# A change to a kernel

A Trainium2 kernel in raw Bass. Each change is traced through the code before it is run; then its result is given, and at the end why.

## The inputs

From the reference program:

~~~python
D_MODEL = 1024
BATCH = 1
SEQ = 256
DEPTH = 2
CHUNK = 64
EPS = 1e-6
ROPE_BASE = 10000.0
RET_HEADS = 4
RET_DIM = 128
RET_VDIM = 128
ATT_HEADS = 8
ATT_DIM = 64
ATT_LEFT_CHUNKS = 8
REL_CLIP = 128
REL_SIZE = CHUNK - 1 + REL_CLIP + 1
SB_HEADS = 16
SB_DIM = 64
SB_BLOCK = 128
N_EXPERTS = 16
N_GROUPS = 4
TOP_K = 2
D_EXPERT = 512
N_EVEN = (DEPTH + 1) // 2
N_ODD = DEPTH // 2
RET_W = RET_HEADS * RET_DIM
RET_VW = RET_HEADS * RET_VDIM
ATT_W = ATT_HEADS * ATT_DIM
EVEN_IN = 2 * RET_W + 2 * RET_VW + 3 * ATT_W
EVEN_MIX = RET_VW + ATT_W
EVEN_SPLITS = (RET_W, 2 * RET_W, 2 * RET_W + RET_VW, 2 * RET_W + 2 * RET_VW,
               2 * RET_W + 2 * RET_VW + ATT_W, 2 * RET_W + 2 * RET_VW + 2 * ATT_W)
SB_W = SB_HEADS * SB_DIM
ODD_IN = 3 * SB_W
HEAD_DIM = 64
ROPE_DIM = HEAD_DIM // 4
ROPE_THETA = 500000.0
Q_BLOCK = 128
FOX_HEADS = D_MODEL // (2 * HEAD_DIM)
NSA_HEADS = D_MODEL // (2 * HEAD_DIM)
NSA_KV_GROUPS = 2
NSA_HPG = NSA_HEADS // NSA_KV_GROUPS
def setup_inputs(seed=0):
    out = dict(first_inputs(seed))
    for name, value in second_inputs(seed + 1).items():
        if name != "x":
            out[name + "_2"] = value
    return out
def setup_inputs(seed=0):
    import zlib
    import numpy as np
    out = dict(_drawn_inputs(seed))
    spreads = {}
    factors = {'att_q_norm_g': 8.0,
     'att_k_norm_g': 3.837,
     'ev_cmp_pos_k_2': 29.431,
     'ev_cmp_pos_v_2': 4.089,
     'od_lambda_2': 8.0,
     'od_subln_g_2': 64.0,
     'att_rel_bias': 3.241}
    for name, (base, spread) in spreads.items():
        noise = np.random.default_rng([zlib.crc32(name.encode()), seed]).standard_normal(out[name].shape)
        drawn = base * np.exp(spread * noise) if base else spread * noise
        out[name] = __import__('jax').numpy.asarray(drawn.astype(out[name].dtype))
    for name, factor in factors.items():
        out[name] = (out[name] * factor).astype(out[name].dtype)
    return out
~~~

## The kernel

This version passes the check below. Parts that the changes do not touch are left out, as marked.

~~~python
import concourse.bass as bass
from concourse import mybir
from contextlib import ExitStack
import numpy as np
F32 = mybir.dt.float32
F32R = mybir.dt.float32r
I32 = mybir.dt.int32
ALU = mybir.AluOpType
ACT = mybir.ActivationFunctionType
AX = mybir.AxisListType
S, D = 256, 1024
TB = S // 128
KD = D // 128
CHUNK = 64
RET_HEADS, RET_DIM = 4, 128
ATT_HEADS = 8
HD = 64
EXPERTS, GROUPS, PER_GROUP, D_EXP = 16, 4, 4, 512
D_FF = 2816
EVEN_IN, ODD_IN, EV_IN, OD_IN = 3584, 3072, 2848, 3072
# ... lines 21 to 26 left out
NEG = -1.0e30
EPS = 1e-6
# ... lines 29 to 35 stand in the diff
EV_ORDER = [3, 4, 5, 0, 1, 2]
class Count:
    def __init__(self, sem, at=0):
        self.sem, self.at, self.n = sem, at, 0
    def up(self):
        self.n += 1
        return self.sem, 1
    def now(self):
        return self.sem, self.at + self.n
class Plan:
    def __init__(self):
        self.tiles, self.chunks, self.turns, self.splits = [], [], {}, []
        self.pe_tiles = self.halves = 0
        self.evac = {"act": 0, "dve": 0}
# ... lines 50 to 52 left out
    def tile(self, user="pe", split=True):
        n = len(self.tiles)
        self.loads[n % RING] += 16
        t = dict(n=n, slot=n % RING, loaded=self.loads[n % RING], user=user, size=TILE)
        if user == "pe":
            t["order"] = self.pe_tiles
            self.pe_tiles += 1
            if split:
                t["split"] = len(self.splits)
                self.splits.append(n)
        else:
            t["order"] = self.others[user]
            self.others[user] += 1
        self.tiles.append(t)
        return n
    def tiles_of(self, count, **kind):
        return [self.tile(**kind) for _ in range(count)]
    def chunk(self, tile, last, evac):
# ... lines 71 to 75 left out
        self.evac[evac] += 1
        self.chunks.append(dict(q=len(self.chunks), tile=tile, ready=ready, evac=evac, done=self.evac[evac]))
# ... lines 78 to 80 left out
        self.n_turns += items
# ... lines 82 to 98 stand in the diff
            group(name, evac, min(512, cols - 512 * j))
    def ada(count):
        for _ in range(count):
            st["ada"].append(p.tiles_of(2, user="ada"))
    def mem():
        st["mem"].append(p.tile(user="mem"))
    def experts(l):
        st[f"moe{l}"] = p.tiles_of(PASSES * PASS_TILES)[0]
    def feed_forward(l):
        st[f"ffn{l}"] = p.tiles_of(3 * FFN_STEPS)[0]
        p.evac["dve"] += 4
    def cross(l):
        t = p.tile()
        st[f"caq{l}"] = (t, [p.chunk(t, i == 1, "act") for i in range(2)])
        t = p.tile()
        st[f"cao{l}"] = (t, [p.chunk(t, i == 3, "dve") for i in range(4)])
    ada(ADA_FIRST)
    for l in range(2):
# ... lines 117 to 132 stand in the diff
    proj("odd_out", D, "dve")
    p.turn("a1h2", KD)
    experts(1)
    for j in EV_ORDER:
        if j == EV_ORDER[-1]:
            st["cmp"] = p.tiles_of(2, split=False)
        group("ev_in", "act", min(512, EV_IN - 512 * j), then=mem if j == EV_ORDER[1] else lambda: None)
# ... lines 140 to 153 left out
def build(nc, a, out):
    plan, st = make_plan()
    tiles, chunks, turns = plan.tiles, plan.chunks, plan.turns
    ctx = ExitStack()
    with ctx:
# ... lines 159 to 175 left out
        GB = sb("row_gains", [128, 3, D])
# ... lines 177 to 180 left out
        CS = sb("constants", [128, a["consts"].shape[1]])
# ... lines 182 to 186 left out
        AG = sb("qk_norm_gains", [128, 3])
# ... lines 188 to 211 left out
        FLAG = sb("overflow_flag", [128, 2], I32)
        FILL = sb("fill", [128, 128], F32R)
        ident, ones = CS[:, 0:128], CS[:, 256:384]
        before = CS[:, 128:256]
        strict = CS[:, 128:512]
        upto = CS[:, 512:640]
        after = CS[:, 640:768]
# ... lines 219 to 235 left out
        ACC = [GB[:, 2, 512 * i:512 * (i + 1)] for i in range(2)]
# ... lines 237 to 252 left out
        ada_used, ada_summed = sem("ada_weights_used"), sem("ada_sums_copied")
        mem_used, mem_taken = sem("mem_weights_used"), sem("mem_keys_values_taken")
        mod_ready = sem("mod_in_psum")
        mod_taken = sem("mod_taken")
# ... lines 257 to 260 left out
        consts_loaded, more_loaded, late_loaded = sem("consts_loaded"), sem("more_loaded"), sem("late_loaded")
# ... lines 262 to 275 left out
        a0_turned, a0_taken = sem("a0_pairs_transposed"), sem("a0_pairs_taken")
        ret_scores, ret_decayed = sem("retention_scores"), sem("retention_decayed")
# ... lines 278 to 286 left out
        scales_ready, gains_loaded, b1_mixed = sem("scales_ready"), sem("gains_loaded"), sem("b1_mixed")
# ... lines 288 to 292 left out
        gates_loaded = sem("gate_biases_loaded")
# ... lines 294 to 329 left out
        def cols(w, lo, n, k0=0, k=KD):
            return w.rearrange("(k p) n -> p k n", p=128)[:, k0:k0 + k, lo:lo + n]
# ... lines 332 to 338 left out
            s = tiles[n]["split"]
# ... lines 340 to 441 left out
        def diff_probs_at(t, i):
            at = (2 * (t % 2) + i) * 384
            return SCRF[:, at:at + 384]
        def diff_turned_at(t):
            return SCRF[:, 1536 + 384 * (t % 2):1920 + 384 * (t % 2)]
        CONSTS, MORE, LATE = 16 * 3, 16 * 8, 16 * 3
        block = ctx.enter_context(nc.Block())
        @block.sync
        def _(eng):
            def free(n, i):
                if n >= RING:
# ... lines 453 to 455 left out
                    elif old["user"] == "pe":
                        eng.wait_ge(weights_used, old["order"] + 1)
                    else:
                        eng.wait_ge({"ada": ada_used, "mem": mem_used}[old["user"]], old["order"] + 1)
            def load_half(n, i, src, k):
                width = src.shape[-1]
                dst = half_of(slot(n), i, k * width).rearrange("p (k n) -> p k n", n=width)
                eng.dma_start(dst, src[:, i * k // 2:(i + 1) * k // 2, :]).then_inc(w_loaded[n % RING][i], 16)
            def load(n, src, k):
                for i in range(2):
                    free(n, i)
                    load_half(n, i, src, k)
            def group(ts, w, lo, width=512):
# ... lines 469 to 489 stand in the diff
                loaded_mems[0] += 1
            def stream(name, w, n):
                for j, (ts, _) in enumerate(st[name]):
                    group(ts, w, 512 * j, min(512, n - 512 * j))
            mats = {"g": "exp_w_gate", "u": "exp_w_up", "d": "exp_w_down"}
            def expert_source(l, kind, group, e, half):
                w = a[mats[kind]][l].rearrange("(g e) (k p) n -> g e p k n", e=PER_GROUP, p=128)
                steps = 2 if kind == "d" else 4
                return w[group, e, :, half * steps:(half + 1) * steps, :]
            def expert_slot(ap, kind):
                return ap.rearrange("p (k n) -> p k n", k=2 if kind == "d" else 4)
            def experts(l):
                base = st[f"moe{l}"]
                first_split = tiles[base]["split"]
                for n in range(base - RING, base):
                    if "split" in tiles[n]:
                        eng.wait_ge(split_ready, 2 * tiles[n]["split"] + 2)
                    else:
                        eng.wait_ge({"ada": ada_used, "mem": mem_used}[tiles[n]["user"]], tiles[n]["order"] + 1)
                with eng.Fori(0, PASSES) as g:
                    for i, (kind, e) in enumerate(PASS_ORDER):
                        for half in range(2):
                            n = base + 2 * i + half
                            src = expert_source(l, kind, g, e, half)
# ... lines 514 to 516 left out
            def overflow(l):
                base = st[f"moe{l}"]
                eng.wait_ge(plan_ready, 2 * l + 1)
                over = eng.value_load(FLAG[0:1, 0:1], min_val=0, max_val=1)
                group = eng.value_load(FLAG[0:1, 1:2], min_val=0, max_val=GROUPS - 1)
                with eng.If(over == 1):
                    eng.wait_ge(split_ready, 2 * (tiles[base + PASSES * PASS_TILES + SPLITS - 1]["split"] + 1))
                    for i, (kind, e) in enumerate(PASS_ORDER):
                        for half in range(2):
                            n = 2 * i + half
                            if n >= RING:
                                eng.wait_ge(ovf[l]["used"], n - RING + 1)
                            eng.dma_start(expert_slot(slot(n), kind), expert_source(l, kind, group, e, half))\
                                .then_inc(ovf_loaded[l][n % RING], 16)
                    eng.wait_ge(ovf[l]["used"], PASS_TILES)
            def feed_forward(l):
# ... lines 533 to 540 left out
                first_split = tiles[base]["split"]
                with eng.Fori(0, (FFN_STEPS - 1) // 2) as it:
                    for j in range(6):
                        n = base + 2 + j
                        src, k = source(j % 3, it * 2 + 1 + j // 3)
                        for x in range(2):
                            eng.wait_ge(split_ready, 2 * (first_split + 2 + j - RING) + x + 1 + it * 12)
                            load_half(n, x, src, k)
                load(base + 3 * FFN_STEPS - 1, down[FFN_STEPS - 1], 2)
            def cross(l):
                load(st[f"caq{l}"][0], cols(a["ca_wq_2"][l], 0, 256), KD)
# ... lines 552 to 572 stand in the diff
            mem()
            stream("odd_out", a["odd_w_out"][0], D)
            experts(1)
            for j, (ts, _) in enumerate(st["ev_in"]):
                lo = 512 * EV_ORDER[j]
                width = min(512, EV_IN - lo)
                if j == 5:
                    for i, w in enumerate(("ev_cmp_w1_k_2", "ev_cmp_w1_v_2")):
# ... lines 581 to 601 left out
        def _(eng):
# ... lines 603 to 610 left out
                eng.wait_ge(split_ready, 2 * (tiles[n]["split"] + 1))
            def products(dst, steps, start=True, stop=True, fresh=None, **kw):
                for i, ((lh, ll), (rh, rl)) in enumerate(steps):
                    if fresh is not None:
                        fresh(i)
                    first, last = start and i == 0, stop and i == len(steps) - 1
# ... lines 617 to 641 left out
            def turns_taken(name):
                first, items = turns[name]
                for e in range(2):
                    eng.wait_ge(turn_taken[e], (first + items) // 2)
            def bank_free(q):
                if q >= 4:
                    eng.wait_ge(copied[chunks[q - 4]["evac"]], chunks[q - 4]["done"])
# ... lines 649 to 684 left out
            def chunk(q, steps, fresh=None):
                bank_free(q)
                finish_chunk(products(B[4 + q % 4][:, 0:steps[0][1][0].shape[-1]], steps, fresh=fresh), q)
            def group(ts, qs, n, fresh, halfway=None):
                for i, t in enumerate(ts):
                    if i and halfway is not None:
                        halfway()
                    split(t)
                    wh, wl = [ap.rearrange("p (k n) -> p k n", k=4) for ap in
                              (high(tiles[t]["split"])[:, 0:4 * n], low(tiles[t]["split"])[:, 0:4 * n])]
                    for tb, q in enumerate(qs):
                        if i == 0:
                            bank_free(q)
                        wait = None if fresh is None or tb else lambda k: fresh(4 * i + k)
                        mm = products(B[4 + q % 4][:, 0:n], [(tokens(4 * i + k, tb), (wh[:, k, :], wl[:, k, :]))
                                                             for k in range(4)], start=i == 0, stop=i == 1, fresh=wait)
                        if i == 1:
                            finish_chunk(mm, q)
                    if i == 0:
                        mm.then_inc(*used.up())
            def project(name, width=lambda j: 512, between=lambda j: None, fresh=None, halfway=lambda j: None):
                for j, (ts, qs) in enumerate(st[name]):
                    group(ts, qs, width(j), None if j else fresh, lambda: halfway(j))
                    between(j)
            def ada_part(j, i, bank):
                t = st["ada"][j][i]
                loaded(t)
                w = slot(t).rearrange("p (k n) -> p k n", k=4)
                for k in range(4):
                    mm = eng.matmul(B[bank][32 * k:32 * (k + 1), :], CF[:, 4 * i + k:4 * i + k + 1].to_broadcast([128, 32]),
                                    w[:, k, :], start=i == 0, stop=i == 1, skip_group_check=True)
                mm.then_inc(ada_used, 1)
            def ada_parts(j, bank):
                for i in range(2):
                    ada_part(j, i, bank)
            def modulate(j, bank, after=0, at=0):
                acc, bank = ACC[j % 2], B[bank]
                eng.wait_ge(ada_summed, j + 1)
                if after:
                    eng.wait_ge(mod_taken, after)
                if (j % 12) // 2 in (2, 5):
                    mm = eng.matmul(bank[:, :], one_in_32.to_broadcast([128, 128]), acc, start=True, stop=True)
                else:
                    for i in range(4):
                        mm = eng.matmul(bank[:, at + i:at + i + 1], acc[:, i * 128:(i + 1) * 128], one_in_32,
                                        start=True, stop=True)
                mm.then_inc(mod_ready, 1)
# ... lines 732 to 751 left out
            def attention(pairs, between=lambda t: None, first=lambda t: None):
                n, u0, o0 = len(pairs.items), pairs.first, pairs.first_out
                nb = len(pairs.out_banks)
                for t in range(n + 2):
                    if t < n:
# ... lines 757 to 760 left out
                        for tb in range(TB):
                            last = len(heads[0]["scores"][tb]) - 1
# ... lines 763 to 949 left out
            def experts(l):
# ... lines 951 to 959 left out
                eng.wait_ge(mod_taken, 16 + 8 * l)
                first_split = tiles[base]["split"]
# ... lines 962 to 972 left out
                with eng.If(over == 1):
# ... lines 974 to 978 left out
                    eng.wait_ge(ovf[l]["y_high"], 1)
# ... lines 980 to 995 stand in the diff
            turn_normed("a0h1")
            P0 = pview(EVEN_IN)
            def turn_a0(x, at):
                if x >= 2:
                    eng.wait_ge(a0_taken, x - 1)
# ... lines 1001 to 1005 left out
            def retention_scores(h):
                b, kT, qT = B[(2, 3, 0, 1)[h]], QK[:, 4 + h, :], QK[:, h, :]
                eng.matmul(b[:, 0:256], kT[:, 0:128], qT, start=True, stop=True)
# ... lines 1009 to 1040 stand in the diff
                        retention_scores(h)
            project("even_in", fresh=by_pair, between=in_even, halfway=within_even)
# ... lines 1043 to 1054 stand in the diff
                        for tb in range(TB):
                            at = S * (k % 2) + 128 * tb
                            block, by = of_normed(k, tb)
                            mm = eng.transpose(B[2 + k // 2][:, at:at + 128], block, by)
                        if k % 2:
# ... lines 1060 to 1075 stand in the diff
            experts(0)
            eng.wait_ge(moe["multiplied"], 2)
            mem_steps(16, 5)
# ... lines 1079 to 1092 stand in the diff
            eng.wait_ge(copied["act"], chunks[st["odd_in"][-1][1][-1]]["done"])
            stay_busy(0, 4)
            turn("a1qk", lambda i, tb: P1[:, tb, i * 128:(i + 1) * 128])
            turns_taken("a1qk")
# ... lines 1097 to 1108 left out
            for t in range(STICKS + 2):
# ... lines 1110 to 1134 left out
                if t in (1, 3, 5, 7):
                    if t > 1:
                        eng.wait_ge(mod_taken, 20 + t // 2)
# ... lines 1138 to 1141 left out
            eng.wait_ge(mod_taken, 24)
# ... lines 1143 to 1243 left out
            def feed_forward(l):
# ... lines 1245 to 1247 left out
                s0, f0 = tiles[base]["split"], FFN_STEPS * l
# ... lines 1249 to 1259 left out
                def down(wait, n, s, first, last):
# ... lines 1261 to 1283 left out
                end = base + 3 * FFN_STEPS - 1
# ... lines 1285 to 1296 left out
            project("od_in", fresh=features_of_x(busy=0), halfway=within_od,
                    between=lambda j: None if j else eng.wait_ge(mem_taken, 4))
# ... lines 1299 to 1310 left out
        def _(eng):
# ... lines 1312 to 1317 left out
            for dst, src in ((CS[:, :], a["consts"]), (GM[:, :, :], a["gains_fm"]), (ABF[:, :, :], a["ada_b_fm"])):
                eng.dma_start(dst, src).then_inc(consts_loaded, 16)
            eng.dma_start(X[:, :, :], a["x"].rearrange("b (t p) d -> p (b t) d", p=128)).then_inc(x_loaded, 16)
            at_split, parts = [0], [0]
            def splits(end):
                while at_split[0] < end:
                    s = at_split[0]
                    at_split[0] += 1
                    t = tiles[plan.splits[s]]
                    for i in range(2):
                        eng.wait_ge(w_loaded[t["slot"]][i], t["loaded"])
                        if s >= SPLITS and i == 0:
                            eng.wait_ge(weights_used, tiles[plan.splits[s - SPLITS]]["order"] + 1)
                        eng.activation(half_of(high(s), i, t["size"]), half_of(slot(t["n"]), i, t["size"]), ACT.Copy)\
                           .then_inc(high_ready, 1)
# ... lines 1333 to 1360 left out
            def take_chunks(qs, dst):
                for i, q in enumerate(qs):
                    c = chunks[q]
                    if c["evac"] == "act":
# ... lines 1365 to 1373 stand in the diff
            sq, warmed = [0], [0]
# ... lines 1375 to 1377 left out
            def square(dst, src, at):
                sq[0] += 1
                eng.activation(dst, src, ACT.Square, accum_out=SS[:, at:at + 1]).then_inc(squares, 1)
            def take_root(src, width, count):
# ... lines 1382 to 1436 left out
                    splits(tiles[ts[1]]["split"] + 3)
# ... lines 1438 to 1590 left out
                return HT[:, i, :]
# ... lines 1592 to 1597 stand in the diff
                eng.activation((MK if kind == "k" else MV)[l].rearrange("p a n -> p (a n)"), B[bank][:, :], ACT.Copy)\
# ... lines 1599 to 1608 left out
            eng.wait_ge(consts_loaded, CONSTS)
# ... lines 1610 to 1612 left out
            for tb in range(TB):
# ... lines 1614 to 1620 stand in the diff
            end = tiles[st["even_in"][-1][0][1]]["split"] + 1
            def take_a0(x, gain=1.0):
                eng.wait_ge(a0_turned, x + 1)
                eng.activation(QK[:, 2 * x:2 * x + 2, :].rearrange("p k n -> p (k n)"), B[x % 2][:, :], ACT.Copy, scale=gain)\
# ... lines 1625 to 1631 stand in the diff
                    eng.wait_ge(by_name[chunks[q]["ready"][0]], chunks[q]["ready"][1])
# ... lines 1633 to 1648 left out
            eng.wait_ge(ret_squared, TB * RET_HEADS)
            take_root(VAR, 8, RET_DIM)
            def in_a0(t):
                if t == 1:
                    for i in range(2):
                        features[0] += 2
# ... lines 1655 to 1663 stand in the diff
            take_turned("a0h2", feature, lambda i: (SCL[:, 1, i:i + 1], MOD[:, 0, 24 + i:25 + i]))
            experts(0)
            norm_x(2)
            eng.wait_ge(scales_ready, 3)
            take_turned("a1h1", feature, lambda i: (SCL[:, 2, i:i + 1], MOD[:, 1, i:i + 1]), True)
# ... lines 1669 to 1675 stand in the diff
                if t < STICKS:
# ... lines 1677 to 1696 left out
            eng.wait_ge(scales_ready, 4)
# ... lines 1698 to 1704 left out
            for j, (ts, qs) in enumerate(st["ev_in"]):
                lo = 512 * EV_ORDER[j]
# ... lines 1707 to 1738 left out
                s = tiles[st[f"caq{l}"][0]]["split"]
# ... lines 1740 to 1746 left out
            def feed_forward(l):
                take_features(KD, lambda k: GM[:, 6 + 3 * l, k:k + 1], 4)
                splits(tiles[st[f"caq{l}"][0]]["split"] + 5)
# ... lines 1750 to 1787 left out
                end = tiles[st[f"ffn{l}"] + 3 * FFN_STEPS - 1]["order"] + 1
# ... lines 1789 to 1814 left out
        def _(eng):
# ... lines 1816 to 1829 left out
            def splits(end):
                while at_split[0] < end:
                    s = at_split[0]
                    at_split[0] += 1
                    n = plan.splits[s]
                    for i in range(2):
                        eng.wait_ge(high_ready, 2 * s + i + 1)
                        low_half(s, n, i, tiles[n]["size"])
# ... lines 1838 to 1881 left out
            def project(name, end=len(plan.splits), between=lambda j: None, before=lambda j: None):
                for j, (ts, _) in enumerate(st[name]):
                    before(j)
                    splits(min(end, tiles[ts[1]]["split"] + 3))
                    between(j)
            def add_projected(name, gate, end=len(plan.splits)):
                for j, (ts, qs) in enumerate(st[name]):
                    splits(min(end, tiles[ts[1]]["split"] + 3))
                    for tb, q in enumerate(qs):
# ... lines 1891 to 1893 left out
                        V(tmp, B[4 + q % 4][:, :], GB[:, gate, j * 512:(j + 1) * 512], ALU.mult).then_inc(copied["dve"], 1)
# ... lines 1895 to 1919 left out
            def add_normed(gain, places, done, new=True):
                seen = set()
                for i, (bank, h, tb) in enumerate(places):
# ... lines 1923 to 1927 left out
                    V(NB[:, tb, to], B[bank][:, :], GB[:, gain, to], ALU.mult).then_inc(taken, 1)
# ... lines 1929 to 1955 left out
                splits(tiles[st[name][1][0][1]]["split"] + 3)
# ... lines 1957 to 1967 left out
            def attention(pairs, ahead=(), between=lambda t: None):
                n, u0, o0 = len(pairs.items), pairs.first, pairs.first_out
                for t in range(n + 3):
# ... lines 1971 to 1995 left out
                    if 1 <= t <= n:
# ... lines 1997 to 2000 left out
                        eng.tensor_copy(pairs.turned(t - 1, 1), B[5][:, 0:pairs.width]).then_inc(probs_copied[1], 1)
# ... lines 2002 to 2041 left out
            def copy_ada(j, bank):
                eng.wait_ge(ada_used, 2 * (j + 1))
                eng.tensor_copy(ACC[j % 2], B[bank][:, :]).then_inc(ada_summed, 1)
            ada_taken = [0]
            def ada_take(j, bank, at=0):
                l, i = j // 12, j % 12
                if j == 16:
                    eng.wait_ge(gates_loaded, 16)
                eng.wait_ge(mod_ready, j + 1)
                bank, to = B[bank], MOD[:, l, 4 * i:4 * i + 4]
                ada_taken[0] += 1
                if i // 2 in (2, 5):
                    g = GB[:, int(i // 2 == 5), (i % 2) * 512:(i % 2 + 1) * 512]
                    V(g, bank[:, :], g, ALU.add).then_inc(mod_taken, 1)
                else:
                    V(to, bank[:, at:at + 4], ABF[:, l, 4 * i:4 * i + 4], ALU.add).then_inc(mod_taken, 1)
                if i in (3, 9):
                    n = 2 * l + i // 6
                    eng.wait_ge(mod_taken, ada_taken[0])
                    at = 8 + 24 * (i // 6)
                    eng.scalar_tensor_tensor(out=SCL[:, n, :], in0=MOD[:, l, at:at + 8], scalar=1.0, in1=GM[:, n, :],
                                             op0=ALU.add, op1=ALU.mult).then_inc(scales_ready, 1)
# ... lines 2064 to 2237 left out
            def experts(l):
# ... lines 2239 to 2243 left out
                splits(first["split"] + SPLITS)
                route(l)
                take_gathered(5 * l, l, 1)
# ... lines 2247 to 2254 stand in the diff
                        t = tiles[first["n"] + i]
# ... lines 2256 to 2273 left out
            eng.wait_ge(consts_loaded, CONSTS)
            eng.tensor_copy(FILL[:, :], ones).then_inc(fill_ready, 1)
            take_turned("mem0", lambda i: MEM_HT[0][:, i, :], lambda i: (GM[:, 10, i:i + 1], None))
            copy_ada(1, 5)
            ada_take(0, 6)
# ... lines 2279 to 2282 left out
            copy_ada(2, 4)
            ada_take(1, 7)
# ... lines 2285 to 2299 stand in the diff
                    tmp = [NB[:, i // 2, (i % 2) * 512:(i % 2 + 1) * 512].rearrange("p (h n) -> p h n", h=8) for i in range(4)]
# ... lines 2301 to 2312 left out
                if j == 4:
                    root(32)
                    eng.wait_ge(copied["act"], chunks[st["even_in"][3][1][1]]["done"])
                    for tb in range(TB):
                        q = P0[:, tb, 2048:3072].rearrange("p (h n) -> p h n", h=16)
# ... lines 2318 to 2330 stand in the diff
                    eng.wait_ge(copied["act"], chunks[st["even_in"][-1][1][-1]]["done"])
                    for h in range(RET_HEADS):
# ... lines 2333 to 2338 left out
                if t == 1:
                    for i in range(2):
                        parts[0] += 2
# ... lines 2342 to 2354 stand in the diff
            take_turned("a1h1", feature, lambda i: (SCL[:, 2, i:i + 1], MOD[:, 1, i:i + 1]), True)
            def in_odd(j):
                if 2 <= j <= ADA_ODD + 1:
                    ada_take(14 + j, 3)
            eng.tensor_scalar(minus_upto, before, 1.0, None, ALU.subtract).then_inc(*vec.up())
            eng.tensor_scalar(minus_ones, ones, -1.0, None, ALU.mult).then_inc(*vec.up())
            eng.tensor_copy(stick_ident, ident).then_inc(*vec.up())
# ... lines 2362 to 2369 stand in the diff
                    eng.wait_ge(stick_high, t - 2)
# ... lines 2371 to 2431 left out
            def in_ev(j):
# ... lines 2433 to 2442 left out
                if j == 2:
# ... lines 2444 to 2447 left out
                    for tb in range(TB):
                        for i in range(4):
                            at = (2312, 2568)[i // 2] + HD * (i % 2)
                            eng.tensor_copy(KD4[:, tb, i, :].rearrange("p (r n) -> p r n", r=2),
                                            wide(P2[:, tb, at:at + HD].unsqueeze(1), 128, 2, HD)).then_inc(*vec.up())
# ... lines 2453 to 2462 left out
                if j == 4:
                    eng.wait_ge(cmp_pe, 1)
                    for i in range(2):
                        src = B[i][:, 0:256].rearrange("p (g c a) -> p a g c", g=2, a=8)
                        for hi in range(2):
                            dst = XS[i][:, 8 * hi:8 * hi + 8, 0:30].rearrange("p a (g c) -> p a g c", g=2)
                            eng.tensor_copy(dst, src[:, :, :, hi:hi + CMP_N]).then_inc(*vec.up())
# ... lines 2470 to 2495 left out
            def in_b0(t):
                if t == 0:
                    eng.wait_ge(cmp_pe, 4)
                    for g in range(2):
                        V(VB[:, 256 * g:256 * (g + 1)].rearrange("p (n d) -> p n d", n=4),
                          wide(B[6][:, 64 * g:64 * (g + 1)].unsqueeze(1), 128, 4, HD),
                          wide(block_mask[:, 4 * g:4 * g + 4].unsqueeze(2), 128, 4, HD), ALU.mult).then_inc(*vec.up())
# ... lines 2503 to 2540 left out
                s = tiles[st[f"caq{l}"][0]]["split"]
# ... lines 2542 to 2548 left out
                splits(tiles[st[f"caq{l}"][0]]["split"] + 5)
# ... lines 2550 to 2589 left out
            for i in range(2):
                V(SCR[:, i, 0:HD], lp[:, 2 * i, :], lp[:, 2 * i + 1, :], ALU.mult).then_inc(*vec.up())
# ... lines 2592 to 2596 left out
            def in_od(j):
                if j == 1:
# ... lines 2599 to 2603 left out
                    eng.tensor_scalar(AG[:, 2:3], AG[:, 2:3], 1.0 - lam_init, None, ALU.mult).then_inc(*vec.up())
# ... lines 2605 to 2627 left out
            low_parts(KD, lambda k: AG[:, 2:3])
            add_normed_project("od_out", 0)
            cross(1)
# ... lines 2631 to 2642 stand in the diff
            for at in (CHUNK, 256 + CHUNK):
# ... lines 2644 to 2646 left out
            eng.dma_start(GB[:, 0:2, :], a["gate_bias"][2:4].partition_broadcast(128)).then_inc(gates_loaded, 16)
            eng.wait_ge(x_ready, 8)
            for dst, src in ((possel[0:8], a["possel"]), (possel[64:72], a["possel"]),
                             (negsel[0:8], a["negsel"]), (negsel[64:72], a["negsel"])):
                eng.dma_start(dst, src).then_inc(aux_loaded, 16)
# ... lines 2652 to 2720 left out
    at = np.clip(np.arange(S)[:, None] - np.arange(S)[None, :], -(CHUNK - 1), 128) + CHUNK - 1
# ... lines 2722 to 2738 left out
~~~

## The check

Each version is built for the chip and then run in the instruction-level simulator with its race detector on. The run must end, and the outputs must be finite and agree with the reference within bounds. A version can fail by a data race, a semaphore race, a deadlock, NaN or inf, wrong values, a read of memory that it has not written, or a refusal by the build. The simulator fills memory that was never written with NaN and refuses most reads of bytes that still belong to an earlier tile. The race detector takes semaphore waits and drains, with what follows from them, as order. Queue order serves between TensorE's matmuls and transposes, except in the row-tile case below; on another engine it does not order a compute instruction's write after an earlier compute instruction's read, whatever the distance. It also counts as data races, when nothing orders them, two engines on one PSUM bank and 32-partition quadrant, reads included; two matmuls from different row tiles of one tiling mode into one bank and quadrant; and two Pool instructions in which different Q7 cores both read or both write the same 16 partitions, the cores being counted from each operand's start partition. A wait on an engine's compute instruction covers its earlier compute instructions. Most reads of SBUF or PSUM bytes last written under another tensor's name are refused, padding included.

## Change 1, to the kernel above

~~~diff
--- before.py
+++ after.py
@@ -29,7 +29,7 @@
 FFN_STEP = 256
 FFN_STEPS = D_FF // FFN_STEP
 PASSES = GROUPS
-ADA_FIRST, ADA_EVEN, ADA_A0, ADA_OUT, ADA_ODD, ADA_A1 = 4, 5, 5, 2, 4, 4
+ADA_FIRST, ADA_EVEN, ADA_A0, ADA_OUT, ADA_ODD, ADA_A1 = 4, 6, 4, 2, 4, 4
 MEM_ORDER = [("k", 0), ("v", 0), ("v", 1), ("k", 1)]
 EVEN_ORDER = [0, 1, 4, 5, 2, 6, 3]
 PASS_TILES = 6 * PER_GROUP
@@ -82,17 +82,13 @@
 def make_plan():
     p = Plan()
     st = {"ada": [], "mem": []}
-    def group(name, evac, width=512, with_ada=False, then=lambda: None):
-        ts, chunk = [], []
+    def group(name, evac, width=512, then=lambda: None):
+        ts = []
         for i in range(2):
             ts.append(p.tile())
             p.tiles[ts[i]]["size"] = 4 * width
             if i == 0:
                 then()
-            if with_ada:
-                chunk.append(p.tile(user="ada"))
-        if with_ada:
-            st["ada"].append(chunk)
         st.setdefault(name, []).append((ts, [p.chunk(ts[1], tb == 1, evac) for tb in range(TB)]))
     def proj(name, cols, evac):
         for j in range(-(-cols // 512)):
@@ -117,16 +113,19 @@
         p.turn(f"mem{l}", KD)
     p.turn("a0h1", KD)
     for j in range(7):
-        group("even_in", "act", with_ada=1 <= j <= ADA_EVEN)
+        ada(1 <= j <= ADA_EVEN)
+        group("even_in", "act")
     ada(ADA_A0)
     for j in range(2):
-        group("even_out", "dve", with_ada=j == 1)
+        ada(j)
+        group("even_out", "dve")
     ada(ADA_OUT - 1)
     p.turn("a0h2", KD)
     experts(0)
     p.turn("a1h1", KD)
     for j in range(6):
-        group("odd_in", "act", with_ada=1 <= j <= ADA_ODD, then=mem if j == 1 else lambda: None)
+        ada(2 <= j <= ADA_ODD + 1)
+        group("odd_in", "act", then=mem if j == 1 else lambda: None)
     p.turn("a1qk", 16)
     ada(ADA_A1)
     mem()
@@ -469,21 +468,11 @@
                 for i, n in enumerate(ts):
                     load(n, cols(w, lo, width, 4 * i, 4), 4)
             loaded_chunks, loaded_mems = [0], [0]
-            def ada_source(i):
-                j = loaded_chunks[0]
-                return cols(a["ada_w"][j // 12], 512 * (j % 12), 512, 4 * i, 4)
             def ada(count=1):
                 for _ in range(count):
-                    for i, n in enumerate(st["ada"][loaded_chunks[0]]):
-                        load(n, ada_source(i), 4)
+                    j = loaded_chunks[0]
                     loaded_chunks[0] += 1
-            def group_with_ada(ts, w, lo, between=lambda: None):
-                for i, n in enumerate(ts):
-                    load(n, cols(w, lo, 512, 4 * i, 4), 4)
-                    if i == 0:
-                        between()
-                    load(st["ada"][loaded_chunks[0]][i], ada_source(i), 4)
-                loaded_chunks[0] += 1
+                    group(st["ada"][j], a["ada_w"][j // 12], 512 * (j % 12))
             def mem():
                 kind, l = MEM_ORDER[loaded_mems[0]]
                 load(st["mem"][loaded_mems[0]], cols(a[{"k": "ca_wk_2", "v": "ca_wv_2"}[kind]][l], 0, MEM_W), KD)
@@ -552,21 +541,21 @@
                 load(st[f"cao{l}"][0], cols(a["ca_wo_2"][l], 0, D, 0, 2), 2)
             ada(ADA_FIRST)
             for j in range(7):
-                load_group = group_with_ada if 1 <= j <= ADA_EVEN else group
-                load_group(st["even_in"][j][0], a["even_w_in"][0], 512 * EVEN_ORDER[j])
+                ada(1 <= j <= ADA_EVEN)
+                group(st["even_in"][j][0], a["even_w_in"][0], 512 * EVEN_ORDER[j])
             ada(ADA_A0)
-            group(st["even_out"][0][0], a["even_w_out"][0], 0)
-            group_with_ada(st["even_out"][1][0], a["even_w_out"][0], 512)
+            for j in range(2):
+                ada(j)
+                group(st["even_out"][j][0], a["even_w_out"][0], 512 * j)
             ada(ADA_OUT - 1)
             experts(0)
-            def overflow_and_mem():
-                overflow(0)
-                mem()
             for j in range(6):
+                ada(2 <= j <= ADA_ODD + 1)
                 if j == 1:
-                    group_with_ada(st["odd_in"][j][0], a["odd_w_in"][0], 512 * j, overflow_and_mem)
-                elif j <= ADA_ODD and j:
-                    group_with_ada(st["odd_in"][j][0], a["odd_w_in"][0], 512 * j)
+                    load(st["odd_in"][1][0][0], cols(a["odd_w_in"][0], 512, 512, 0, 4), 4)
+                    overflow(0)
+                    mem()
+                    load(st["odd_in"][1][0][1], cols(a["odd_w_in"][0], 512, 512, 4, 4), 4)
                 else:
                     group(st["odd_in"][j][0], a["odd_w_in"][0], 512 * j)
             ada(ADA_A1)
@@ -980,16 +969,17 @@
                     scatter(ovf[l], 1, [(PASSES, 0)])
                     eng.wait_ge(ovf[l]["added"], 4)
             eng.wait_ge(c_ready, 1)
+            ada_parts(0, 4)
             eng.wait_ge(consts_loaded, CONSTS)
-            ada_parts(0, 4)
             turn_normed("mem0")
             ada_parts(1, 5)
             modulate(0, 6)
             turn("mem1", lambda i, tb: NB[:, tb, i * 128:(i + 1) * 128])
             ada_parts(2, 4)
             modulate(1, 7)
-            ada_parts(3, 5)
+            ada_part(3, 0, 5)
             modulate(2, 6, 1)
+            ada_part(3, 1, 5)
             modulate(3, 7, 2)
             eng.wait_ge(mod_taken, 4)
             eng.wait_ge(fill_ready, 1)
@@ -1009,32 +999,37 @@
                 eng.matmul(b[:, 256:384], kT[:, 128:256], qT[:, 128:256], start=True, stop=True)\
                     .then_inc(ret_scores, 1)
             def retention_values(h):
-                eng.wait_ge(ret_decayed, (3, 4, 4, 4)[h])
+                eng.wait_ge(ret_decayed, (1, 2, 3, 4)[h])
+                if h == 2:
+                    eng.wait_ge(ret_decayed, 4)
                 at = 256 * (h % 2)
                 b, s_, v = B[2 + h // 2], SCR[:, h, :], (lambda jb: P0[:, jb, 1024 + 128 * h:1152 + 128 * h])
                 eng.matmul(b[:, at:at + 128], s_[:, 0:128], v(0), start=True, stop=True)
                 eng.matmul(b[:, at + 128:at + 256], s_[:, 128:256], v(0), start=True, stop=False)
                 eng.matmul(b[:, at + 128:at + 256], s_[:, 256:384], v(1), start=False, stop=True).then_inc(ret_values, 1)
             def in_even(j):
-                if 1 <= j <= ADA_EVEN:
-                    ada_part(3 + j, 1, 2)
+                if j <= ADA_EVEN - 2:
+                    modulate(4 + j, 3, 4 + j)
                 if j == 3:
                     eng.wait_ge(a0_rotated, 1)
                     for x in range(4):
                         turn_a0(x, 256 * x)
                 if j == 5:
                     eng.wait_ge(a0_normed, 1)
+                    modulate(9, 3, 9, 400)
                     for x in range(4):
                         turn_a0(4 + x, 2048 + 256 * x)
-                if j == 6:
-                    eng.wait_ge(mod_taken, 4 + ADA_EVEN)
+                    eng.wait_ge(a0_taken, 4)
                     for h in range(2):
                         retention_scores(h)
             def within_even(j):
-                if 2 <= j <= ADA_EVEN + 1:
-                    modulate(2 + j, 3, 2 + j)
-                if 1 <= j <= ADA_EVEN:
-                    ada_part(3 + j, 0, 2)
+                if j == 0:
+                    turns_taken("a0h1")
+                if j <= ADA_EVEN - 2:
+                    ada_parts(4 + j, 2)
+                if j == 5:
+                    eng.wait_ge(a0_taken, 4)
+                    ada_parts(9, 0)
                 if j == 6:
                     eng.wait_ge(a0_taken, 8)
                     for h in range(2, RET_HEADS):
@@ -1043,12 +1038,12 @@
             for h in range(RET_HEADS):
                 retention_values(h)
             eng.wait_ge(copied["act"], chunks[st["even_in"][5][1][1]]["done"])
-            ada_parts(9, 6)
+            ada_parts(10, 6)
             def in_a0(t):
-                if t <= 4:
-                    modulate(9 + t, 7, 9 + t)
-                if t < 4:
-                    ada_parts(10 + t, 6)
+                if t <= 3:
+                    modulate(10 + t, 7, 10 + t)
+                if t < 3:
+                    ada_parts(11 + t, 6)
                 if t == 1:
                     eng.wait_ge(a0_mixed, 1)
                     for k in range(RET_HEADS):
@@ -1060,16 +1055,14 @@
                             mm.then_inc(feature_turned, 2)
                     features_wait(RET_HEADS)
             attention(Pairs("a0", P0), in_a0)
+            ada_parts(14, 0)
             eng.wait_ge(mod_taken, 14)
             eng.wait_ge(out_split, PAIR_OUTS["a0"])
             eo = [q for _, qs in st["even_out"] for q in qs]
-            def in_out(j):
-                if j:
-                    ada_part(14, 1, 0)
-            project("even_out", halfway=lambda j: ada_part(14, 0, 0) if j else None, between=in_out)
+            project("even_out", between=lambda j: None if j else modulate(14, 1))
             eng.wait_ge(copied["dve"], chunks[eo[1]]["done"])
             ada_parts(15, 6)
-            modulate(14, 7, at=256)
+            eng.wait_ge(mod_taken, 15)
             turn_normed("a0h2")
             turns_taken("a0h2")
             modulate(15, 7, at=260)
@@ -1079,14 +1072,12 @@
             turn_normed("a1h1", (2, 2, 2, 2))
             def in_odd(j):
                 if 1 <= j <= ADA_ODD:
-                    ada_part(15 + j, 1, 2)
+                    modulate(15 + j, 3, 15 + j)
             def within_odd(j):
                 if j == 0:
                     eng.wait_ge(mem_taken, 1)
-                if 2 <= j <= ADA_ODD + 1:
-                    modulate(14 + j, 3, 14 + j)
                 if 1 <= j <= ADA_ODD:
-                    ada_part(15 + j, 0, 2)
+                    ada_parts(15 + j, 2)
             project("odd_in", fresh=by_pair, between=in_odd, halfway=within_odd)
             eng.wait_ge(mod_taken, 20)
             P1 = pview(ODD_IN)
@@ -1365,9 +1356,12 @@
                         eng.wait_ge(by_name[c["ready"][0]], c["ready"][1])
                         o = dst(i)
                         eng.activation(o, B[4 + q % 4][:, 0:o.shape[-1]], ACT.Copy).then_inc(copied["act"], 1)
-            def take_project(name, dst, end=len(plan.splits), first=lambda j: None, then=lambda j: None):
+            def take_project(name, dst, end=len(plan.splits), first=lambda j: None, then=lambda j: None,
+                             before=lambda j, end: None):
                 for j, (ts, qs) in enumerate(st[name]):
-                    splits(min(end, tiles[ts[1]]["split"] + 3))
+                    last = min(end, tiles[ts[1]]["split"] + 3)
+                    before(j, last)
+                    splits(last)
                     first(j)
                     take_chunks(qs, lambda i: dst(j, i))
                     then(j)
@@ -1592,6 +1586,10 @@
             def copy_ada(j, bank):
                 eng.wait_ge(ada_used, 2 * (j + 1))
                 eng.activation(ACC[j % 2], B[bank][:, :], ACT.Copy).then_inc(ada_summed, 1)
+            def splits_and_ada(end, j, bank):
+                splits(end - 1)
+                copy_ada(j, bank)
+                splits(end)
             def take_mem(m, bank):
                 kind, l = MEM_ORDER[m]
                 eng.wait_ge(mem_used, m + 1)
@@ -1614,7 +1612,7 @@
                 square(PR[:, tb * D:(tb + 1) * D], X[:, tb, :], tb)
             eng.wait_ge(squares, sq[0])
             take_root(SS, TB, D)
-            splits(tiles[st["even_in"][0][0][0]]["split"] + 2)
+            splits(tiles[st["even_in"][0][0][0]]["split"] + 1)
             eng.wait_ge(scales_ready, 1)
             take_turned("a0h1", feature, lambda i: (SCL[:, 0, i:i + 1], MOD[:, 0, i:i + 1]), True)
             P0 = pview(EVEN_IN)
@@ -1625,7 +1623,10 @@
                     .then_inc(a0_taken, 1)
             for j, (ts, qs) in enumerate(st["even_in"]):
                 at = 512 * EVEN_ORDER[j]
-                splits(min(end, tiles[ts[1]]["split"] + 3))
+                last = min(end, tiles[ts[1]]["split"] + 3)
+                if j < ADA_EVEN:
+                    splits_and_ada(last, 4 + j, 0 if j == 5 else 2)
+                splits(last)
                 if j == 4:
                     root(32, HD)
                 for tb, q in enumerate(qs):
@@ -1655,9 +1656,12 @@
                         eng.wait_ge(feature_turned, features[0])
                         eng.activation(HH[:, 2 * i:2 * i + 2, :].rearrange("p k n -> p (k n)"), B[2 + i][:, :], ACT.Copy)\
                             .then_inc(features_high, 2)
+                if t < 3:
+                    copy_ada(11 + t, 6)
+            copy_ada(10, 6)
             attention(Pairs("a0", P0), AHEAD["a0"], in_a0)
+            copy_ada(14, 0)
             take_project("even_out", None, tiles[st["even_out"][-1][0][1]]["split"] + 1)
-            copy_ada(14, 0)
             norm_x(1)
             copy_ada(15, 6)
             eng.wait_ge(scales_ready, 2)
@@ -1669,7 +1673,8 @@
             take_mem(0, 5)
             P1 = pview(ODD_IN)
             take_project("odd_in", lambda j, tb: P1[:, tb, j * 512:(j + 1) * 512],
-                         tiles[st["odd_in"][-1][0][1]]["split"] + 1)
+                         tiles[st["odd_in"][-1][0][1]]["split"] + 1,
+                         before=lambda j, last: splits_and_ada(last, 15 + j, 2) if 1 <= j <= ADA_ODD else None)
             take_turned("a1qk", lambda i: QK[:, i, :], lambda i: (HD ** -0.5, None) if i < 8 else None)
             eng.preload_act_table_set("natural_log_exp_and_others")
             for t in range(STICKS + 3):
@@ -2247,8 +2252,7 @@
                 low_gathered(5 * l)
                 copy_back(5 * l, 0)
                 if l == 0:
-                    for j in (14, 15):
-                        ada_take(j, 7, 256 + 4 * (j - 14))
+                    ada_take(15, 7, 260)
                 eng.wait_ge(backs_copied, 5 * l + 1)
                 with eng.Fori(0, PASSES) as p:
                     def low_at(i):
@@ -2285,15 +2289,14 @@
             copy_ada(3, 5)
             ada_take(2, 6)
             ada_take(3, 7)
-            splits(tiles[st["even_in"][0][0][0]]["split"] + 2)
+            splits(tiles[st["even_in"][0][0][0]]["split"] + 1)
             eng.wait_ge(scales_ready, 1)
             take_turned("a0h1", feature, lambda i: (SCL[:, 0, i:i + 1], MOD[:, 0, i:i + 1]), True)
-            eng.wait_ge(more_loaded, MORE)
-            eng.tensor_scalar(AG[:, 0:1], AG[:, 0:1], HD ** -0.5, None, ALU.mult).then_inc(*vec.up())
             P0 = pview(EVEN_IN)
             def in_even(j):
-                if 2 <= j <= ADA_EVEN + 1:
-                    ada_take(2 + j, 3)
+                if j == 3:
+                    eng.wait_ge(more_loaded, MORE)
+                    eng.tensor_scalar(AG[:, 0:1], AG[:, 0:1], HD ** -0.5, None, ALU.mult).then_inc(*vec.up())
                 if j == 2:
                     eng.wait_ge(copied["act"], chunks[st["even_in"][1][1][1]]["done"])
                     eng.wait_ge(late_loaded, LATE)
@@ -2318,13 +2321,12 @@
                         ins = V(q, q, wide(RSD[:, 16 * tb:16 * tb + 16].unsqueeze(2), 128, 16, HD), ALU.mult)
                     ins.then_inc(a0_normed, 1)
             project("even_in", tiles[st["even_in"][-1][0][1]]["split"] + 1, in_even,
-                    lambda j: copy_ada(2 + j, 2) if 2 <= j <= ADA_EVEN + 1 else None)
+                    lambda j: ada_take(3 + j, 3, 400 if j == ADA_EVEN else 0) if 1 <= j <= ADA_EVEN else None)
             eng.wait_ge(more_loaded, MORE)
-            for i, h in enumerate((2, 3, 0, 1)):
-                eng.wait_ge(ret_scores, i + 1)
+            for h in range(RET_HEADS):
+                eng.wait_ge(ret_scores, h + 1)
                 V(SCR[:, h, :], B[(2, 3, 0, 1)[h]][:, 0:384], SCR[:, h, :], ALU.mult).then_inc(ret_decayed, 1)
             eng.wait_ge(bias_masked, 1)
-            copy_ada(9, 6)
             def in_a0(t):
                 if t == 0:
                     root(8)
@@ -2342,13 +2344,12 @@
                         eng.wait_ge(features_high, parts[0])
                         hl, hh = [ap[:, 2 * i:2 * i + 2, :].rearrange("p k n -> p (k n)") for ap in (HL, HH)]
                         V(hl, B[2 + i][:, :], hh.bitcast(F32), ALU.subtract).then_inc(features_split, 2)
-                if t < 4:
-                    copy_ada(10 + t, 6)
-                if t <= 4:
-                    ada_take(9 + t, 7)
+                if t <= 3:
+                    ada_take(10 + t, 7)
             attention(Pairs("a0", P0), AHEAD["a0"], in_a0)
             add_projected("even_out", 0, tiles[st["even_out"][-1][0][1]]["split"] + 1)
             norm_x()
+            ada_take(14, 1)
             take_turned("a0h2", feature, lambda i: (SCL[:, 1, i:i + 1], MOD[:, 0, 24 + i:25 + i]))
             experts(0)
             norm_x()
@@ -2362,8 +2363,7 @@
             eng.tensor_scalar(stick_mask, strict, 1.0, 2.0 ** 100, ALU.subtract, ALU.mult).then_inc(*vec.up())
             settle()
             eng.memset(FINI[:, :], 0.0).then_inc(stick_consts, 1)
-            project("odd_in", tiles[st["odd_in"][-1][0][1]]["split"] + 1, in_odd,
-                    lambda j: copy_ada(14 + j, 2) if 2 <= j <= ADA_ODD + 1 else None)
+            project("odd_in", tiles[st["odd_in"][-1][0][1]]["split"] + 1, before=in_odd)
             take_turned("a1qk", lambda i: QK[:, i, :], lambda i: (HD ** -0.5, None) if i < 8 else None)
             for t in range(STICKS + 3):
                 if t >= 3:
@@ -2631,12 +2631,12 @@
             feed_forward(1)
         @block.gpsimd
         def _(eng):
+            eng.wait_ge(scales_ready, 1)
             for dst, src in ((AG[:, :], a["qk_gains"]), (GB[:, 0:2, :], a["gate_bias"][0:2].partition_broadcast(128)),
                              (RW[:, :, :], cols(a["router_w"], 0, 16)), (RB[:, :], a["router_b"].partition_broadcast(128)),
                              (POS[:, :, :], a["cmp_pos"]), (W2[:, :], a["cmp_w2"]), (PI[:, :], a["positions_fm"]),
                              (FB[:, :], a["fox_bias"].partition_broadcast(128))):
                 eng.dma_start(dst, src).then_inc(more_loaded, 16)
-            eng.wait_ge(scales_ready, 1)
             for dst, src in ((bias, a["rel_bias"]), (EARLY, a["early"]), (SCR[:, 0:RET_HEADS, :], a["decay"])):
                 eng.dma_start(dst, src).then_inc(late_loaded, 16)
             eng.wait_ge(late_loaded, LATE)
~~~

### Trace

1. The diff, in order.
- Plan constants: ADA_EVEN 5→6, ADA_A0 5→4.
- `group`: ada tiles no longer interleave. `ada(cond)` now places both tiles of a chunk before a group.
- Sync: `ada`, the even_in/even_out/odd_in loads and the overflow and mem order follow that.
- TensorE prologue: ada chunk 0 precedes the `consts_loaded` wait, and chunk 3 is split around modulate(2).
- Retention: new `ret_decayed` counts, and score/value order on B0–B3.
- `in_even`/`within_even`: ada on B2 (chunk 9 on B0), modulate on B3, chunk 9 at column 400; `mod_taken` wait removed.
- a0, even_out, odd_in on TensorE: chunks shift by one, with 14 on B0/B1.
- ScalarE: takes over `copy_ada` for chunks 4 to 13 and 16 to 19; `splits_and_ada`.
- VectorE: `ada_take` moves to `before`, and the `more_loaded` wait moves into `in_even` j == 3.
- GpSimd: `scales_ready` wait moves ahead of the eight MORE DMAs.

2. Tile order, plan against sync. Plan: ada(4), then for j=0 a group, for j=1..6 two ada tiles then the group, ada(4), ada(0), group, ada(1), group, ada(1). Chunks: 4+6+4+1+1 = 16. Sync runs the same sequence. odd_in: ada at j=2..5, four chunks (16..19), plus 4 for A1. With j == 1 the plan puts mem after the first tile; sync loads tile, overflow, mem, tile. These agree.

3. Prologue. Does `ada_parts(0, 4)` need constants? It reads CF after `c_ready` and the slot after `loaded(t)`; `one_in_32` first appears in modulate(0), after the wait. Bank 5 for `ada_part(3, 0, 5)`: modulate(1) waited `ada_summed` 2, so the copy out of B5 is done. That closes it.

4. ACC reuse by ScalarE. Chunk 6 writes ACC[0], read by modulate(4). copy_ada(6) waits `ada_used` 14, raised by a matmul after modulate(4) on TensorE, and that engine's matmuls complete in program order. Chunk 9 behaves likewise: its ada matmuls follow modulate(8), and modulate(7) precedes that. Chunk 4 against VectorE's chunk 2 copy: modulate(2) waited `ada_summed` 3 before. Bank 2: ada_parts(5) follows modulate(4), which waited `ada_summed` 5. Ordered.

5. GpSimd and gate biases. `GB[:, 0:2, :]` is filled by one of eight DMAs counted on `more_loaded` (128). They are now issued only after `scales_ready` ≥ 1, raised by VectorE in `ada_take(3, 7)` (i == 3). So no VectorE instruction up to that point can be behind them.

6. Who touches GB row 0 first? `ada_take(4, 3)` has l=0, i=4, i // 2 == 2, so it runs `g = GB[:, 0, 0:512]` and `V(g, bank[:, :], g, ALU.add)`: a read and a write of DMA-loaded bytes. Its waits are `mod_ready` 5; the `gates_loaded` wait is only for j == 16. It now runs from the `before` lambda at j = 1 (3 + j = 4).

7. Does a `more_loaded` wait come earlier? The old code had `eng.wait_ge(more_loaded, MORE)` before the project call. The new one stands in `in_even` under `j == 3`. `project` runs before(0), splits, between(0), before(1)=ada_take(4), splits, between(1), before(2)=ada_take(5), between(2), before(3)=ada_take(6), splits, between(3). So chunks 4 and 5, exactly the ones of layer 0 that add into GB row 0, both precede the wait. The `late_loaded` wait in `in_even` j == 2 comes after ada_take(4) and (5) as well.

8. Could the order arrive through another engine? `mod_ready` 5 comes from modulate(4, 3, 4), which waits `ada_summed` 5 and `mod_taken` 4. `ada_summed` 5 comes from ScalarE's `copy_ada(4, 2)` at j=0, which waits `ada_used` 10, from matmuls on CF and the ring slots. The ring waits on splits and uses. None of the printed waits is on `more_loaded`. `take_turned("a0h1")` bodies are partly left out, but they are the generic feature copy. The DMA write to GB row 0 and the VectorE read-add-write are therefore unordered. The Trainium skill's DMA page says only the full completion count means that all data has landed; nothing waits for it here. If the DMA came second, it would even erase the modulated gate.

9. Bank 3 around chunk 9. `in_even(5)` on TensorE: `modulate(9, 3, 9, 400)`, turns 4..7 into B0/B1 with `a0_taken` waits up to 6, `a0_taken` 4, then `retention_scores(0)` in B2 and (1) in B3 columns 0:384. VectorE reads B3 columns 400:404 in `ada_take(9, 3, 400)` at before(6). Is `mod_taken` 10 awaited? The old `mod_taken` wait before the scores is removed, and printed `a0_taken` increments are ScalarE's, after `a0_turned`. Disjoint columns do not help: the skill's PSUM page has two engines colliding by bank and quadrant whatever the columns. On the printed lines this is a second unordered pair; part of ScalarE's loop is left out.

10. Retention values. VectorE decays h=0..3 from B2, B3, B0, B1. values(0) writes B2 after count 1, values(1) B2 after 2, values(2) B3 after 4. Each bank has been read before it is written. Scores are issued 0,1 in `in_even(5)`, then 2,3 in `within_even(6)`, matching the new loop order.

11. Chunk 9 in B0. ada_parts(9, 0) follows `a0_taken` 4; modulate(9) waits `ada_summed` 10 before turn 4 overwrites B0. Closed.

12. Chunk 14: `modulate(14, 1)` fills B1 and `eng.wait_ge(mod_taken, 15)` precedes `turn_normed("a0h2")`. VectorE's `ada_take(14, 1)` follows `norm_x()`, whose root depends on no later turn in the printed lines, so no cycle shows.

13. Chunks 16..19: modulate(15+j) waits `mod_taken` 15+j; ada_take(14+j) at before(j), j=2..5, takes 16..19. The counts match.

14. Weighing. The GB race is met first, at even_in j=1, and no printed wait closes it on any schedule. The B3 conflict follows at j=5/6. Whether loaded bytes happen to arrive in time does not alter the missing order, which the race detector works from. A data race is the forecast.

Verdict before the run: it fails with a data race (chance of passing: 4 in 100).

### Result

The version failed with a data race.

~~~text
RaceCondition: Single-core race (core 0)
READ(row_gains) without proper synchronization with prior op WRITE(row_gains) that updates more_loaded to 32, but this READ only waited on more_loaded >= 0. The prior op is SDMA packets on SWDGE queue 0 (qPoolDynamic) engines 0,1,2,3,4,5,6,7,8,9,10,11,12,13,14,15 (#1 on engine 0).
Prior Instruction I-13632 :  PL DMACopy out=[dt.float32@row_gains_set:[[3072, 128], [1, 2048]]] in=[dt.float32@in_gate_bias_set:[[0, 128], [1, 2048]]] queue=qPoolDynamic mode=Copy oob_is_err=True cce_op=AluOpType.bypass single_packet=False ant_dge_precooked=False  update:S[more_loaded]+=16
Current Instruction I-10809 : DVE TensorTensor wait:S[mod_in_psum]>=5 out=[dt.float32@row_gains_set:[[3072, 128], [1, 512]]] in=[dt.float32@banks_set+1536:[[4096, 128], [1, 512]], dt.float32@row_gains_set:[[3072, 128], [1, 512]]] op=AluOpType.add  update:S[mod_taken]++1
~~~

## Trying a fix

Steps 5 to 8 found it: `READ(row_gains)` is `ada_take(4, 3)`, held only by `mod_in_psum` 5, while the `gate_bias` DMA, second of eight, takes `more_loaded` to 32. A full-count wait is needed before `before(1)`. Step 9's missing `mod_taken` 10 ahead of the scores in B3 is mended too.

~~~diff
--- before.py
+++ after.py
@@ -1021,4 +1021,5 @@
                         turn_a0(4 + x, 2048 + 256 * x)
                     eng.wait_ge(a0_taken, 4)
+                    eng.wait_ge(mod_taken, ADA_EVEN + 4)
                     for h in range(2):
                         retention_scores(h)
@@ -2295,6 +2296,7 @@
             P0 = pview(EVEN_IN)
             def in_even(j):
+                if j == 0:
+                    eng.wait_ge(more_loaded, MORE)
                 if j == 3:
-                    eng.wait_ge(more_loaded, MORE)
                     eng.tensor_scalar(AG[:, 0:1], AG[:, 0:1], HD ** -0.5, None, ALU.mult).then_inc(*vec.up())
                 if j == 2:
~~~

`between(0)` precedes `before(1)` on VectorE, so all eight DMAs have landed before row 0 is touched; GpSimd needs only `scales_ready` 1, raised earlier. `mod_taken` 10 comes from `ada_take(9, 3, 400)`, whose `mod_ready` 10 TensorE raises before the new wait, and the last splits need only earlier weights, so no cycle shows. The remaining risk is another bank or ring fault in left-out lines that the first message hid. Chance of passing: 73 in 100.

The patched version passed the check.

The run confirms that both waits are enough for the check; the patched version was not run on a chip. It cures the gate race. It gives up the overlap of the DMAs with VectorE's work from `between(0)` to j = 3; a semaphore of its own for the gate DMA would wait for less. The `mod_taken` hunk was not tested alone, so it is not proven needed. The forecast's claim about the last splits guesses at left-out lines.

## Why change 1 failed

The deciding rule, from the Trainium skill's DMA page, is that only the full completion count shows that a DMA's data has landed. In the earlier passing kernel, `eng.wait_ge(more_loaded, MORE)` stood before the project call, ahead of each add into GB row 0. A chip is exposed too: the add can take stale gates, or the late DMA can erase the sum. The failing version was not run on a chip, so wrong values there were not observed.

The trace in hindsight. The forecast of a data race was right. Step 7 decided it, with steps 6 and 8 tracing the waits. Step 1 is false in "a0, even_out, odd_in on TensorE: chunks shift by one": only a0 shifts, from 9 first to 10; even_out keeps 14 and odd_in keeps 16 to 19. Step 9's bank 3 conflict stands on the printed lines, but no run showed it: the first run stopped earlier, and the patched version already holds a wait for `mod_taken` 10 there. Steps 8 and 9 rested partly on left-out lines.

To carry over. When a wait for a DMA's semaphore moves later, or work on the loaded buffer moves earlier, list each first touch of the buffer in call order. Check that each is ordered after the full count, by a wait on its own engine or by one carried over from another engine.
